# Transformer layer: gated linear and differential attention, then mixture of experts

A Trainium2 kernel in raw Bass, and a series of changes to it. Each change is traced through the code, then its result is given.

The kernel normalises 768 token rows in six tiles of 128, turns them on the tensor engine and multiplies them with six 512-column slices of `w_in`, each operand split into a high and a low part. From the products it computes a four-head gated linear attention in both directions and a four-head differential attention with rotary positions; the first shares `BODY` = 24 steps with the rotary work of the second. Both results are normalised per head, gated or scaled, multiplied by `w_out` and added to `X`; a second norm, a router and 16 experts with gathered rows follow. The sync engine loads weights, the tensor engine writes `ps`, and the scalar, vector and gpsimd engines share the elementwise work. Named semaphores order the engines with cumulative counts, and a `Chain` on the scalar, vector and gpsimd engines counts increments so that `own` can wait for that engine's earlier marked instructions.

## The inputs

The reference program's inputs, by name, type and shape:

~~~text
x_prompt: float32 [1, 256, 1024]
x_sample: float32 [1, 512, 1024]
norm1_g: float32 [1, 1024]
w_in: float32 [1, 1024, 3104]
gla_wg_f: float32 [1, 16, 256]
gla_bg_f: float32 [1, 256]
gla_wg_b: float32 [1, 16, 256]
gla_bg_b: float32 [1, 256]
gla_norm_g: float32 [1, 128]
qk_norm_q: float32 [1, 64]
qk_norm_k: float32 [1, 64]
lambda_q1: float32 [1, 64]
lambda_k1: float32 [1, 64]
lambda_q2: float32 [1, 64]
lambda_k2: float32 [1, 64]
diff_norm_g: float32 [1, 128]
w_out: float32 [1, 1024, 1024]
norm2_g: float32 [1, 1024]
w_router: float32 [1, 1024, 16]
w_gate: float32 [1, 16, 1024, 2048]
w_up: float32 [1, 16, 1024, 2048]
w_down: float32 [1, 16, 2048, 1024]
~~~

## The kernel

This version passes the check below. Parts that the changes do not touch are left out, as marked.

~~~python
from contextlib import ExitStack
import numpy as np
import concourse.bass as bass
from concourse import mybir
from concourse.alu_op_type import AluOpType as ALU
ACT = mybir.ActivationFunctionType
F32 = mybir.dt.float32
F32R = mybir.dt.float32r
U32 = mybir.dt.uint32
AX_X = mybir.AxisListType.X
P = 128
D = 1024
KD = D // P
T_PROMPT, T_SAMPLE = 256, 512
TOK = T_PROMPT + T_SAMPLE
NT = TOK // P
GROUPS = ((0, 2), (2, 4))
HEADS = 4
DK, DV = 64, 128
RANK = 16
CHUNK = 64
NCH = TOK // CHUNK
SL = 512
C_QK, C_V, C_OG, C_LR = 0, 512, 1024, 1536
C_DQ, C_DK, C_DV = 1568, 2080, 2592
SLICES = (C_QK, C_V, C_DQ, C_DV, C_DK, C_OG)
FIRST = 2
BODY = 4 * NT
EPS = 1e-6
TAU = 16.0
LAM_INIT = 0.2
NE = 16
FE = 2 * D
CAP_P, CAP_S = 2 * T_PROMPT // NE, 2 * T_SAMPLE // NE
CAP = CAP_P + CAP_S
FS = 512
NS = FE // FS
FC = FS // P
NQ = NE * NS
RAW = 8
CONV = 4
AHEAD = 3
TW = 2048
def rotary(i):
    if not 0 <= i < BODY or (i // NT) % 2:
        return None
    return i // NT // 2 * NT + i % NT
# ... lines 48 to 62 left out
def evacuated_by(kind):
    return {"dqk": "dve", "gate": "both"}.get(kind, "act")
def weight_plan():
    order = []
    for q in range(NQ):
        order += [("g", q, 0), ("g", q, 1), ("u", q, 0), ("u", q, 1)]
        if q >= 1:
            order += [("d", q - 1, 0), ("d", q - 1, 1)]
    return order + [("d", NQ - 1, 0), ("d", NQ - 1, 1)]
class Chain:
    def __init__(self, eng, sem):
        self.eng, self.sem, self.n, self.base = eng, sem, 0, 0
    def mark(self, ins):
        self.n += 1
        return ins.then_inc(self.sem, 1)
    def own(self):
        self.eng.wait_ge(self.sem, self.base + self.n)
    def link(self, ins):
        self.mark(ins)
        self.own()
def build(nc, a, y_prompt, y_sample, h2_dram):
    ctx = ExitStack()
    with ctx:
        def sb(name, shape, dt=F32):
            return ctx.enter_context(nc.sbuf_tensor(name, shape, dt))
        def sem(name):
            return ctx.enter_context(nc.semaphore(name))
        ps = ctx.enter_context(nc.psum_tensor("ps", [P, 8, 512], F32))
# ... lines 91 to 93 left out
        def at(name, off, shape, dt=F32):
            return nc.alloc_sbuf_tensor_at(name, shape, dt, offset=origin + off)
# ... lines 96 to 110 left out
        Q = at("Q", 65536, [P, HEADS, TOK])
        K = at("K", 77824, [P, HEADS, TOK])
        V = at("V", 90112, [P, NT, SL])
        VD = at("VD", 102400, [P, NT, SL])
        QT = at("QT", 114688, [P, HEADS, TOK])
        KT = at("KT", 126976, [P, HEADS, TOK])
        OA = at("OA", 65536, [P, HEADS, NT, DV])
        OG = at("OG", 77824, [P, NT, SL])
        OD = at("OD", 90112, [P, NT, SL])
        MTl = at("MTl", 114688, [P, NT, KD, P], F32R)
        X = at("X", 139264, [P, NT, D])
# ... lines 122 to 166 left out
        XE = at("XE", 188416, [P, D])
# ... lines 168 to 223 left out
        UNITS = tile_plan()
        NCONST = 17
        def unit_of(kind, s, t):
            return UNITS.index((kind, s, t))
        def slice_end(n):
            last = ("qk", 3, 1) if n == 0 else ("tok", n, NT - 1) if ("tok", n, 0) in UNITS else ("dqk", n, NT - 1)
            return UNITS.index(last) + 1
        def freed_count(u):
            who = evacuated_by(UNITS[u][0])
            if who == "both":
                return (s_zb, s_absz)[UNITS[u][2]], 2 * UNITS[u][1] + 2
            n = sum(evacuated_by(k[0]) == who for k in UNITS[:u + 1])
            return {"dve": s_free_d, "act": s_free_a}[who], n
        LR_COPIED = freed_count(unit_of("lr", 0, 1))
        n_free_a = sum(evacuated_by(k[0]) == "act" for k in UNITS)
        n_free_d = sum(evacuated_by(k[0]) == "dve" for k in UNITS)
        TILES = weight_plan()
        NTI = len(TILES)
        assert NTI % RAW == 0 and NTI % CONV == 0
        place = {t: n for n, t in enumerate(TILES)}
        def tile_used(kind, q):
            return s_used, place[kind, q, 1] + 1
        ATT = [(g, h, t) for g in range(2) for t in range(GROUPS[g][1]) for h in range(HEADS)]
        block = ctx.enter_context(nc.Block())
        @block.sync
        def _(sp):
            def load_rows(t):
                src = a["x_prompt"][0] if t < 2 else a["x_sample"][0]
                r = t if t < 2 else t - 2
                sp.dma_start(X[:, t, :], src[r * P:(r + 1) * P, :]).then_inc(s_x[t], 16)
            def load_slice(n):
                src = a["w_in"][0][:, SLICES[n]:SLICES[n] + SL].rearrange("(k p) n -> p k n", p=P)
                sp.dma_start(slice_raw[n % 2][:], src).then_inc(s_win[n % 2], 16)
            load_rows(0)
            load_rows(1)
# ... lines 259 to 264 left out
            with nc.allow_non_contiguous_dma(reason="256 gate biases, one a partition and head"):
                sp.dma_start(bg[0:DK, :], a["gla_bg_f"][0].rearrange("(h d) -> d h", d=DK)).then_inc(s_const, 16)
                sp.dma_start(bg[DK:P, :], a["gla_bg_b"][0].rearrange("(h d) -> d h", d=DK)).then_inc(s_const, 16)
            sp.dma_start(tabs[:].rearrange("p a b c -> p (a b c)"), a["rot"]).then_inc(s_const, 16)
            sp.dma_start(scanm[:], a["scan_mask"]).then_inc(s_const, 16)
            sp.dma_start(pmask[:].rearrange("p a b -> p (a b)"), a["pair_mask"]).then_inc(s_const, 16)
            sp.dma_start(og_gain[:, 0, :], a["gla_norm_g"][0:1, :].broadcast_to([P, DV])).then_inc(s_const, 16)
            sp.dma_start(og_gain[:, 1, :], a["diff_norm_g"][0:1, :].broadcast_to([P, DV])).then_inc(s_const, 16)
            for m, name in enumerate(("lambda_q1", "lambda_k1", "lambda_q2", "lambda_k2")):
                sp.dma_start(lamv[:, m, :], a[name][0:1, :].broadcast_to([P, DK])).then_inc(s_const, 16)
# ... lines 275 to 279 left out
            for n in range(2, len(SLICES)):
                sp.wait_ge(s_unit, slice_end(n - 2))
                load_slice(n)
            def load_w_out(f):
                sp.dma_start(slice_raw[f][:], a["w_out"][0][:, f * SL:(f + 1) * SL]
                             .rearrange("(k p) n -> p k n", p=P)).then_inc(s_wout[f], 16)
            sp.wait_ge(s_unit, slice_end(len(SLICES) - 2))
            load_w_out(0)
            sp.wait_ge(s_unit, len(UNITS))
            for t in range(NT):
                load_rows(t)
# ... lines 291 to 294 left out
            def load_tile(n):
                kind, q, part_ = TILES[n]
                e, s = q // NS, q % NS
                rows, cols = (slice(s * FS + part_ * 256, s * FS + part_ * 256 + 256), slice(0, D)) \
                    if kind == "d" else (slice(part_ * 512, part_ * 512 + 512), slice(s * FS, (s + 1) * FS))
                src = a[{"g": "w_gate", "u": "w_up", "d": "w_down"}[kind]][0][e, rows, cols]
                sp.dma_start(raw[:, n % RAW, :].rearrange("p (k c) -> p k c", k=2 if kind == "d" else 4),
                             src.rearrange("(k p) c -> p k c", p=P)).then_inc(s_land[n % RAW], 16)
            for t in range(NT):
                if t == NT - 2:
# ... lines 305 to 321 left out
        def _(pool):
# ... lines 323 to 326 left out
            pool.dma_start(wg[RANK:2 * RANK, :, DK:P], a["gla_wg_b"][0].rearrange("r (h d) -> r h d", h=HEADS))\
                .then_inc(s_wg, 16)
            pool.memset(eps[:], EPS).then_inc(s_eps, 1)
            ch.link(pool.memset(states[:], 0.0))
            pool.memset(Ssb[:], 0.0).then_inc(s_zero, 1)
            def swap_halves(v):
# ... lines 333 to 336 left out
                B = tabs[:, 2 * s + 1, pos, :]
# ... lines 338 to 340 left out
                for lo, hi in ((0, 32), (32, 0)):
                    pool.tensor_tensor(o3[:, :, lo:lo + 32], y3[:, :, hi:hi + 32],
                                       B[:, lo:lo + 32].unsqueeze(1).broadcast_to([P, 8, 32]),
                                       ALU.mult).then_inc(s_swap, 1)
            def last_minus(h):
                pool.wait_ge(s_mid, h + 1)
                pool.tensor_tensor(zT2[:].rearrange("p (n c) -> p n c", n=NCH),
                                   blast[:].unsqueeze(2).broadcast_to([P, NCH, CHUNK]),
                                   cum[:].rearrange("p (n c) -> p n c", n=NCH), ALU.subtract).then_inc(s_dlast, 1)
            def state_factors(h):
                pool.wait_ge(s_e4, h + 1)
                pool.tensor_tensor(khat[:], khat[:], K[:, h, :], ALU.mult).then_inc(s_kh, 1)
            def inter_queries(h):
                pool.wait_ge(s_e3, h + 1)
                pool.tensor_tensor(qhat[:], qhat[:], Q[:, h, :], ALU.mult).then_inc(s_qh, 1)
            last_minus(0)
            state_factors(0)
# ... lines 358 to 369 left out
            def gather(e):
                if e >= 1:
                    pool.wait_ge(s_xtp, 2 * e)
                pool.indirect_dma_start(out=XE[0:CAP, :], out_offset=None, in_=h2_dram,
                                        in_offset=bass.IndirectOffsetOnAxis(ap=gidx[0:CAP, e:e + 1], axis=0))\
                    .then_inc(s_gat, 16)
# ... lines 376 to 398 left out
        def _(pe):
            def bank(b):
                return ps[:, b, :]
            def turn_norm(t):
                pe.wait_ge(s_hn1, t + 1)
                if t >= 2:
                    pe.wait_ge(s_ht_d, 2 * (t - 1))
                for k in range(KD):
                    mm = pe.transpose(ps[:, 4 + 2 * (t % 2) + k // 4, (k % 4) * P:(k % 4 + 1) * P],
                                      hn[:, t % 2, k * P:(k + 1) * P], ident[:])
                    if k % 4 == 3:
                        mm.then_inc(s_tr1, 1)
            def three(out, lh, ll, rh, rl, k):
                pe.matmul(out, lh, rh, start=(k == 0), stop=False)
                pe.matmul(out, ll, rh, start=False, stop=False)
                return pe.matmul(out, lh, rl, start=False, stop=(k == KD - 1))
            def slice_ready(n, k):
                pe.wait_ge(s_wih, KD * n + k + 1)
                pe.wait_ge(s_wil, KD * n + k + 1)
            def unit(kind, s, t):
# ... lines 419 to 453 left out
                else:
                    for k in range(KD):
                        if t == 0:
                            slice_ready(s, k)
                        mm = three(bank(b), HTh[:, k, t * P:(t + 1) * P], HTl[:, t, k, :],
                                   wih[:, k, :], slice_low[s % 2][:, k, :], k)
                mm.then_inc(s_unit, 1)
            def scores(h, g):
                t0, n = GROUPS[g]
# ... lines 463 to 475 left out
            def turn_keys(h, g):
                t0, n = GROUPS[g]
                if g == 0:
                    pe.wait_ge(s_kh, h + 1)
                    pe.wait_ge(s_pred, 2 * h + 1)
                for t in range(n):
                    mm = pe.transpose(ps[:, 6 + g, t * P:(t + 1) * P],
                                      khat[:, (t0 + t) * P:(t0 + t + 1) * P], ident[:])
                mm.then_inc(s_kt, 1)
# ... lines 485 to 548 left out
            for i in range(len(ATT) + 4):
# ... lines 550 to 570 left out
                if i >= 4:
# ... lines 572 to 580 left out
                    mm.then_inc(s_pv, 1)
            def turn(src, b0, done):
                for k in range(KD):
                    mm = pe.transpose(ps[:, b0 + k // 4, (k % 4) * P:(k % 4 + 1) * P], src(k), ident[:])
                    if k % 4 == 3:
                        mm.then_inc(done, 1)
            for t in range(NT + 3):
                if t < NT:
# ... lines 589 to 636 left out
            def turn_rows(e, half):
                if half == 0:
                    pe.wait_ge(s_gat, 16 * (e + 1))
                else:
                    pe.wait_ge(s_xtl, 2 * e + 1)
                for k in range(4 * half, 4 * half + 4):
                    mm = pe.transpose(ps[:, 7, (k % 4) * CAP:(k % 4 + 1) * CAP],
                                      XE[0:CAP, k * P:(k + 1) * P], ident[0:CAP, 0:CAP])
                mm.then_inc(s_xtp, 1)
            def products(out, parts, rhs_h, rhs_l, first, last):
                hi, lo = parts
                pe.matmul(out, hi, rhs_h, start=first, stop=False)
                pe.matmul(out, lo, rhs_h, start=False, stop=False)
                return pe.matmul(out, hi, rhs_l, start=False, stop=last)
# ... lines 651 to 673 left out
            def turn_hidden(q):
                pe.wait_ge(s_hid, q + 1)
                if q >= 1:
                    pe.wait_ge(s_gtl, q)
                for f in range(FC):
                    mm = pe.transpose(ps[:, 6, f * CAP:(f + 1) * CAP], hid[0:CAP, f * P:(f + 1) * P],
                                      ident[0:CAP, 0:CAP])
                mm.then_inc(s_hT, 1)
            def down(q):
                pe.wait_ge(s_gtl, q + 1)
                if q % NS == 0 and q >= NS:
                    pe.wait_ge(s_y, 2 * (q // NS))
                use_tile(place["d", q, 0])
                use_tile(place["d", q, 1])
# ... lines 688 to 704 left out
                if turns:
                    turn_rows(e + 1, 1)
                if q >= 1:
                    down(q - 1)
            turn_hidden(NQ - 1)
            down(NQ - 1)
        @block.scalar
        def _(act):
            ch = Chain(act, s_act)
            act.preload_act_table_set("sqrt_and_others")
            act.dma_start(gnorm1[:], a["norm1_g"][0:1, :].broadcast_to([P, D])).then_inc(s_first, 16)
            act.dma_start(ident[:], a["ident"]).then_inc(s_first, 16)
            def root(out, sums, done):
                act.activation(out, sums, ACT.Sqrt, scale=1.0 / D, bias=eps[:, 0:1]).then_inc(done, 1)
            def high_parts(n):
                if n >= 1:
                    act.wait_ge(s_unit, slice_end(n - 1))
                act.wait_ge(s_win[n % 2], 16 * (n // 2 + 1))
                for k in range(KD):
                    act.copy(wih[:, k, :], slice_raw[n % 2][:, k, :]).then_inc(s_wih, 1)
            def norm_root(t):
                act.wait_ge(s_x[t], 16)
                ch.link(act.activation(junk1[:], X[:, t, :], ACT.Square, accum_out=st[:, t:t + 1]))
                root(st[:, 16 + t:17 + t], st[:, t:t + 1], s_rt1)
            def norm_turned(t):
                for f in range(2):
                    act.wait_ge(s_tr1, 2 * t + f + 1)
                    act.copy(HTh[:, 4 * f:4 * f + 4, t * P:(t + 1) * P],
                             ps[:, 4 + 2 * (t % 2) + f, :].rearrange("p (k c) -> p k c", k=4)).then_inc(s_ht_a, 1)
            def copy_unit(kind, s, t):
                u = unit_of(kind, s, t)
                b = u % 4
                act.wait_ge(s_unit, u + 1)
                if kind == "qk":
                    t0, n = (0, T_PROMPT) if t == 0 else (T_PROMPT, T_SAMPLE)
# ... lines 740 to 755 left out
            def squares(i):
                v = rotary(i)
                act.wait_ge(s_unit, unit_of("dqk", FIRST + i // NT, i % NT) + 1)
                if v >= 2:
                    act.wait_ge(s_t1, v - 1)
                    act.wait_ge(s_swap, 2 * (v - 1))
                act.activation(yr[v % 2][:], ps[:, unit_of("dqk", FIRST + i // NT, i % NT) % 4, :], ACT.Square)\
                    .then_inc(s_sq, 1)
            def root_qk(v):
                b8 = 8 * (v % 2)
                act.wait_ge(s_sumq, v + 1)
                out = st[:, 40 + b8:48 + b8]
                ch.link(act.activation(out, st[:, 24 + b8:32 + b8], ACT.Ln, scale=1.0 / DK, bias=eps[:, 0:1]))
                act.activation(out, out, ACT.Exp, scale=-0.5).then_inc(s_rtq, 1)
            def softplus(h):
                if h >= 1:
                    act.wait_ge(s_kt, 2 * h)
                for g, (t0, n) in enumerate(GROUPS):
                    if g == 0:
                        act.wait_ge(s_unit, unit_of("gate", h, 0) + 1)
                    else:
                        act.wait_ge(s_zb, 2 * h + 1)
                    act.activation(zT2[:, t0 * P:(t0 + n) * P], ps[:, unit_of("gate", h, g) % 4, 0:n * P], ACT.Abs,
                                   bias=bg[:, h:h + 1]).then_inc(s_absz, 1)
                act.wait_ge(s_absz, 2 * h + 2)
                ch.link(act.activation(zT2[:], zT2[:], ACT.Exp, scale=-1.0))
                act.activation(zT2[:], zT2[:], ACT.Ln, bias=1.0).then_inc(s_sp, 1)
            def factors(h):
                act.wait_ge(s_dmid, h + 1)
                if h >= 1:
                    act.wait_ge(s_u, 2 * h)
                ch.mark(act.activation(qtil[:], zT1[:], ACT.Exp, scale=1.0 / TAU))
                act.activation(ktil[:], zT1[:], ACT.Exp, scale=-1.0 / TAU).then_inc(s_e1, 1)
                act.wait_ge(s_dlast, h + 1)
                act.activation(khat[:], zT2[:], ACT.Exp, scale=1.0 / TAU).then_inc(s_e4, 1)
            def inter_factors(h):
                act.wait_ge(s_mid, h + 1)
                if h >= 1:
                    act.wait_ge(s_o, 2 * h)
                act.activation(qhat[:], cum[:], ACT.Exp, scale=1.0 / TAU).then_inc(s_e3, 1)
                act.activation(decay[:], blast[:], ACT.Exp, scale=1.0 / TAU).then_inc(s_dec, 1)
            def keys_copied(h, g):
                t0, n = GROUPS[g]
                act.wait_ge(s_kt, 2 * h + g + 1)
                act.copy(khT[:, t0:t0 + n, :], ps[:, 6 + g, 0:n * P].rearrange("p (t c) -> p t c", t=n))\
                    .then_inc(s_ktc, 1)
            def out_copied(h, g):
                t0, n = GROUPS[g]
                act.wait_ge(s_o, 2 * h + g + 1)
                act.copy(OA[:, h, t0:t0 + n, :], ps[:, 4 + g, 0:n * P].rearrange("p (t c) -> p t c", t=n))\
                    .then_inc(s_oc, 1)
            act.wait_ge(s_eps, 1)
            norm_root(0)
            norm_root(1)
            high_parts(0)
            norm_turned(0)
            norm_turned(1)
            for t in range(2, NT):
                norm_root(t)
            act.preload_act_table_set("natural_log_exp_and_others")
            act.wait_ge(s_wlr, 16)
            act.copy(wlrh[:], wlr[:]).then_inc(s_lrh, 1)
            for c in range(4):
                norm_turned(c + 2)
                copy_unit("qk", c, 0)
            for c in range(4):
                if c == 3:
                    high_parts(1)
                copy_unit("qk", c, 1)
            copy_unit("lr", 0, 0)
            copy_unit("lr", 0, 1)
            act.wait_ge(s_lamd, 1)
            act.activation(nlam[:, 2:4], nlam[:, 0:2], ACT.Exp).then_inc(s_lame, 1)
            for t in range(NT):
                if t == NT - 1:
# ... lines 831 to 837 left out
            for i in range(BODY):
# ... lines 839 to 852 left out
                if t == 0:
                    keys_copied(h, 0)
                    keys_copied(h, 1)
                if t == 1 and h + 1 < HEADS:
                    softplus(h + 1)
                if t == 3 and h + 1 < HEADS:
                    factors(h + 1)
                if t == 4:
                    out_copied(h, 0)
                    out_copied(h, 1)
                    if h + 1 < HEADS:
                        inter_factors(h + 1)
            act.wait_ge(s_free_a, n_free_a)
            act.activation(OG[:], OG[:], ACT.Silu).then_inc(s_ego, 1)
            act.preload_act_table_set("natural_log_exp_and_others")
            def wout_high_part(f, k):
                act.wait_ge(s_wout[f], 16)
                act.copy(wout_high[f][:, k, :], slice_raw[f][:, k, :]).then_inc(s_woh, 1)
            for i in range(len(ATT) + 4):
                if i < len(ATT):
                    g, h, t = ATT[i]
# ... lines 874 to 877 left out
                    for m in range(2):
                        act.activation(prob[i % 3][:, m, 0:n], ps[:, 2 * (i % 3) + m, 0:n], ACT.Exp,
                                       bias=st[:, 56 + 2 * (i % 2) + m:57 + 2 * (i % 2) + m],
                                       accum_out=st[:, 60 + 2 * (i % 2) + m:61 + 2 * (i % 2) + m]).then_inc(s_p, 1)
                if 1 <= i <= len(ATT):
                    v = i - 1
# ... lines 884 to 886 left out
                    if v >= 2:
                        act.wait_ge(s_wt, v - 1)
                    act.mul(wmix[v % 2][:, 0:n], prob[v % 3][:, 1, 0:n], st[:, 164 + b:165 + b]).then_inc(s_cm, 1)
                if 3 <= i < len(ATT) + 3:
                    v = i - 3
# ... lines 892 to 896 left out
                             .rearrange("p (t c) -> p t c", t=n)).then_inc(s_wtc, 1)
                if i >= 4:
                    v = i - 4
                    g, h, t = ATT[v]
                    act.wait_ge(s_pv, v + 1)
                    act.copy(OD[:, GROUPS[g][0] + t, h * DV:(h + 1) * DV], ps[:, 7, 0:DV]).then_inc(s_pvc, 1)
                if 6 <= i < 6 + 2 * KD and i % 2 == 0:
                    wout_high_part(0, (i - 6) // 2)
            act.wait_ge(s_hs, 1)
            act.activation(st[:, 112:160], st[:, 112:160], ACT.Sqrt).then_inc(s_rte, 1)
            act.wait_ge(s_s, len(ATT))
            for k in range(KD):
                wout_high_part(1, k)
            for t in range(NT + 2):
                if t < NT:
                    for f in range(2):
                        act.wait_ge(s_mt, 2 * t + f + 1)
                        act.copy(HTh[:, 4 * f:4 * f + 4, t * P:(t + 1) * P],
                                 ps[:, f, :].rearrange("p (k c) -> p k c", k=4)).then_inc(s_mta, 1)
                if 1 <= t <= NT:
                    v = t - 1
                    act.wait_ge(s_x1, 2 * (v + 1))
                    ch.link(act.activation(junk[:], X[:, v, :], ACT.Square, accum_out=st[:, v:v + 1]))
                    root(st[:, 16 + v:17 + v], st[:, v:v + 1], s_rt2)
                if t >= 2:
                    v = t - 2
                    act.wait_ge(s_tr2, 2 * v + 1)
                    if v >= 2:
                        act.wait_ge(s_lg, v - 1)
                    act.copy(h2T[v % 2][:, 0:4, :],
                             ps[:, 2, :].rearrange("p (k c) -> p k c", k=4)).then_inc(s_h2a, 1)
            act.wait_ge(s_lmx, 1)
            act.activation(st[:, 64:160], st[:, 64:160], ACT.Exp).then_inc(s_lex, 1)
            def split(n):
                act.wait_ge(s_land[n % RAW], 16 * (n // RAW + 1))
                if n >= CONV:
                    act.wait_ge(s_used, n - CONV + 1)
                act.copy(wh[:, n % CONV, :], raw[:, n % RAW, :]).then_inc(s_wh, 1)
            def xt_copy(e, half):
                act.wait_ge(s_xtp, 2 * e + (half + 1))
                act.copy(XTh[e % 2][:, 4 * half:4 * half + 4, :],
                         ps[:, 7, 0:4 * CAP].rearrange("p (k c) -> p k c", k=4)).then_inc(s_xth, 1)
# ... lines 939 to 947 left out
            def turned(q):
                act.wait_ge(s_hT, q + 1)
                act.copy(gTh[:], ps[:, 6, 0:FC * CAP].rearrange("p (f c) -> p f c", f=FC)).then_inc(s_gth, 1)
# ... lines 951 to 973 left out
        def _(dve):
            ch = Chain(dve, s_dve)
            def low_parts(n):
                for k in range(KD):
                    dve.wait_ge(s_wih, KD * n + k + 1)
                    dve.tensor_tensor(slice_low[n % 2][:, k, :], slice_raw[n % 2][:, k, :],
                                      wih[:, k, :].bitcast(F32), ALU.subtract).then_inc(s_wil, 1)
            def normed(t):
                dve.wait_ge(s_rt1, t + 1)
                ch.link(dve.reciprocal(st[:, 16 + t:17 + t], st[:, 16 + t:17 + t]))
                if t >= 2:
                    dve.wait_ge(s_tr1, 2 * (t - 1))
                dve.scalar_tensor_tensor(hn[:, t % 2, :], X[:, t, :], st[:, 16 + t:17 + t], gnorm1[:],
                                         ALU.mult, ALU.mult).then_inc(s_hn1, 1)
            def norm_low(t):
                for f in range(2):
                    dve.wait_ge(s_ht_a, 2 * t + f + 1)
                    dve.tensor_tensor(HTl[:, t, 4 * f:4 * f + 4, :],
                                      ps[:, 4 + 2 * (t % 2) + f, :].rearrange("p (k c) -> p k c", k=4),
                                      HTh[:, 4 * f:4 * f + 4, t * P:(t + 1) * P].bitcast(F32),
                                      ALU.subtract).then_inc(s_ht_d, 1)
            by_chunk = lambda x: x[:].rearrange("p (n c) -> p n c", n=NCH)
            def below_zero(h):
                if h >= 1:
                    dve.wait_ge(s_sc, 2 * h)
                for g in (1, 0):
                    t0, n = GROUPS[g]
                    if g == 1:
                        dve.wait_ge(s_unit, unit_of("gate", h, 1) + 1)
                    else:
                        dve.wait_ge(s_absz, 2 * h + 1)
                    dve.tensor_scalar(zT1[:, t0 * P:(t0 + n) * P], ps[:, unit_of("gate", h, g) % 4, 0:n * P], bg[:, h:h + 1], 0.0,
                                      ALU.add, ALU.min).then_inc(s_zb, 1)
            def sums(h):
                dve.wait_ge(s_sp, h + 1)
                dve.wait_ge(s_zb, 2 * h + 2)
                ch.link(dve.tensor_tensor(zT2[:], zT1[:], zT2[:], ALU.subtract))
                if h >= 1:
                    dve.wait_ge(s_e3, h)
                    dve.wait_ge(s_dlast, h)
                dve.tensor_tensor_scan(cum[0:DK], scanm[0:DK], zT2[0:DK], 0.0, ALU.mult, ALU.add)
                dve.tensor_tensor_scan(cum[DK:P, ::-1], scanm[DK:P, ::-1], zT2[DK:P, ::-1], 0.0,
                                       ALU.mult, ALU.add).then_inc(s_cum, 1)
                dve.wait_ge(s_cum, h + 1)
                if h >= 1:
                    dve.wait_ge(s_dec, h)
                dve.tensor_copy(bmid[0:DK], by_chunk(cum)[0:DK, :, CHUNK // 2 - 1])
                dve.tensor_copy(bmid[DK:P], by_chunk(cum)[DK:P, :, CHUNK // 2])
                dve.tensor_copy(blast[0:DK], by_chunk(cum)[0:DK, :, CHUNK - 1])
                dve.tensor_copy(blast[DK:P], by_chunk(cum)[DK:P, :, 0]).then_inc(s_mid, 1)
                dve.wait_ge(s_mid, h + 1)
                dve.tensor_tensor(by_chunk(zT1), by_chunk(cum), bmid[:].unsqueeze(2).broadcast_to([P, NCH, CHUNK]),
                                  ALU.subtract).then_inc(s_dmid, 1)
            def score_factors(h):
                dve.wait_ge(s_e1, h + 1)
                dve.tensor_tensor(qtil[:], qtil[:], Q[:, h, :], ALU.mult).then_inc(s_qt, 1)
                dve.tensor_tensor(ktil[:], ktil[:], K[:, h, :], ALU.mult).then_inc(s_qt, 1)
            def mask(h, g):
                t0, n = GROUPS[g]
                dve.wait_ge(s_sc, 2 * h + g + 1)
                if h >= 1 and g == 0:
                    dve.wait_ge(s_o, 2 * h)
                for d in range(2):
                    src = ps[:, (6 if g == 0 else 4) + d, 0:n * P]
                    last = dve.copy_predicated(Ssb[:, t0:t0 + n, :],
                                               pmask[:, d, :].unsqueeze(1).broadcast_to([P, n, P]),
                                               src.rearrange("p (t c) -> p t c", t=n))
                    if d == 0:
                        ch.link(last)
                last.then_inc(s_pred, 1)
            def carry(h, g):
                t0, n = GROUPS[g]
                dve.wait_ge(s_u, 2 * h + g + 1)
                dve.wait_ge(s_dec, h + 1)
                c0, nc_ = 2 * t0, 2 * n
                for m in range(nc_ - 1):
                    for d, c, nxt in ((0, c0 + m, c0 + m + 1), (1, c0 + nc_ - 1 - m, c0 + nc_ - 2 - m)):
                        r = slice(d * DK, (d + 1) * DK)
                        t = c // 2 - t0
                        b = (4 if g == 0 else 6) + c % 2
                        last = dve.scalar_tensor_tensor(states[r, nxt, :], states[r, c, :], decay[r, c:c + 1],
                                                        ps[r, b, t * P:(t + 1) * P], ALU.mult, ALU.add)
                    if m < nc_ - 2:
                        ch.link(last)
                last.then_inc(s_st, 1)
            def sum_squares(v):
                b8 = 8 * (v % 2)
                dve.wait_ge(s_sq, v + 1)
                dve.tensor_reduce(st[:, 24 + b8:32 + b8], yr[v % 2][:].rearrange("p (m c) -> p m c", m=8),
                                  AX_X, ALU.add).then_inc(s_sumq, 1)
            def rope_add(v):
                dve.wait_ge(s_swap, 2 * (v + 1))
                dve.wait_ge(s_t1, v + 1)
                dve.tensor_tensor(t1[v % 3][:], t1[v % 3][:], t2[:], ALU.add).then_inc(s_rope, 1)
            def scaled(i):
                v = rotary(i)
                s, t = v // NT, v % NT
                pos = t if t < 2 else t - 2
                b8 = 8 * (v % 2)
                u = unit_of("dqk", FIRST + i // NT, i % NT)
                root, sums, work = st[:, 40 + b8:48 + b8], st[:, 24 + b8:32 + b8], st[:, 168 + b8:176 + b8]
                dve.wait_ge(s_rtq, v + 1)
                ch.link(dve.scalar_tensor_tensor(work, sums, DK * EPS, root, ALU.add, ALU.mult))
                ch.link(dve.scalar_tensor_tensor(work, work, -0.5 / DK, root, ALU.mult, ALU.mult))
                ch.link(dve.scalar_tensor_tensor(root, work, 1.5, root, ALU.add, ALU.mult))
                dve.tensor_tensor(yr[v % 2][:].rearrange("p (m c) -> p m c", m=8),
                                  ps[:, u % 4, :].rearrange("p (m c) -> p m c", m=8),
                                  st[:, 40 + b8:48 + b8].unsqueeze(2).broadcast_to([P, 8, DK]),
                                  ALU.mult).then_inc(s_free_d, 1)
                dve.wait_ge(s_free_d, v + 1)
                if v >= 3:
                    dve.wait_ge(s_unit, unit_of("rope", 0, v - 3) + 1)
                dve.tensor_tensor(t1[v % 3][:].rearrange("p (m c) -> p m c", m=8),
                                  yr[v % 2][:].rearrange("p (m c) -> p m c", m=8),
                                  tabs[:, 2 * s, pos, :].unsqueeze(1).broadcast_to([P, 8, DK]),
                                  ALU.mult).then_inc(s_t1, 1)
            dve.wait_ge(s_first, 32)
            normed(0)
# ... lines 1092 to 1107 left out
            for s in range(2):
                for ab in range(2):
                    m = 2 * s + ab
                    dve.tensor_tensor(tabs[:, m, :, :], tabs[:, m, :, :],
                                      gains[:, m, :].unsqueeze(1).broadcast_to([P, 4, DK]),
                                      ALU.mult).then_inc(s_tab, 1)
            ch.mark(dve.tensor_tensor_reduce(lamv[:, 0, :], lamv[:, 0, :], lamv[:, 1, :], 1.0, 0.0,
                                             ALU.mult, ALU.add, nlam[:, 0:1]))
            dve.tensor_tensor_reduce(lamv[:, 2, :], lamv[:, 2, :], lamv[:, 3, :], 1.0, 0.0,
                                     ALU.mult, ALU.add, nlam[:, 1:2]).then_inc(s_lamd, 1)
            ch.mark(dve.tensor_scalar(og_gain[:, 1, :], og_gain[:, 1, :], 1.0 - LAM_INIT, None, ALU.mult))
            dve.wait_ge(s_lame, 1)
# ... lines 1120 to 1127 left out
            for i in range(BODY):
# ... lines 1129 to 1132 left out
                v = rotary(i)
                if v is not None:
                    sum_squares(v)
                if rotary(i - 1) is not None:
                    rope_add(rotary(i - 1))
                if t == NT - 1 and h + 1 < HEADS:
                    low_parts(FIRST + h + 1)
                if v is not None:
                    scaled(i)
                if t == 1:
                    if h + 1 < HEADS:
                        below_zero(h + 1)
                    carry(h, 0)
                    carry(h, 1)
                if t == 2 and h + 1 < HEADS:
                    sums(h + 1)
                if t == 4 and h + 1 < HEADS:
                    score_factors(h + 1)
            hsums = st[:, 64:112].rearrange("p (t m) -> p t m", t=NT)
            roots = st[:, 112:160].rearrange("p (t m) -> p t m", t=NT)
            heads = lambda x: x.rearrange("p (h c) -> p h c", h=HEADS)
            def rows(m, t):
                return OA[:, :, t, :] if m == 0 else heads(OD[:, t, :])
            def head_squares(m, t):
                ch.link(dve.tensor_tensor(heads(square[m][:]), rows(m, t), rows(m, t), ALU.mult))
            def head_sums(m, t):
                ch.mark(dve.tensor_reduce(hsums[:, t, 4 * m:4 * m + 4], heads(square[m][:]), AX_X, ALU.add))
            def head_gain(m, t):
                ch.mark(dve.tensor_tensor(rows(m, t), rows(m, t),
                                          og_gain[:, m, :].unsqueeze(1).broadcast_to([P, HEADS, DV]), ALU.mult))
            def head_gate(m, t):
                ch.own()
                ch.mark(dve.tensor_tensor(rows(m, t), rows(m, t), heads(OG[:, t, :]), ALU.mult))
            def beside(i):
                if i == 0:
                    dve.wait_ge(s_oc, 2 * HEADS)
                    dve.wait_ge(s_ego, 1)
                if i < 4 * NT:
                    t = i // 4
                    ch.own()
                    (head_squares, head_sums, head_gain, head_gate)[i % 4](0, t)
                if i >= 8 and (i - 8) % 4 == 0:
                    t = (i - 8) // 4
                    dve.wait_ge(s_pvc, 4 * (t + 1))
                    head_squares(1, t)
                    head_sums(1, t)
                    head_gain(1, t)
            def wout_low_part(f, k):
                dve.wait_ge(s_woh, KD * f + k + 1)
                dve.tensor_tensor(wout_low[f][:, k, :], slice_raw[f][:, k, :], wout_high[f][:, k, :].bitcast(F32),
                                  ALU.subtract).then_inc(s_wol, 1)
            for i in range(len(ATT) + 2):
# ... lines 1185 to 1192 left out
                if 1 <= i <= len(ATT):
# ... lines 1194 to 1199 left out
                    dve.tensor_tensor(st[:, 164 + b:165 + b], st[:, 161 + b:162 + b], nlam[:, 0:1],
                                      ALU.mult).then_inc(s_c, 1)
                if i >= 2:
                    v = i - 2
# ... lines 1204 to 1206 left out
                    dve.scalar_tensor_tensor(wmix[v % 2][:, 0:n], prob[v % 3][:, 0, 0:n],
                                             st[:, 160 + b:161 + b], wmix[v % 2][:, 0:n],
                                             ALU.mult, ALU.add).then_inc(s_w, 1)
                if 1 <= i <= len(ATT):
                    beside(i - 1)
                if 8 <= i < 8 + 2 * KD and i % 2 == 0:
                    wout_low_part(0, (i - 8) // 2)
            for t in (NT - 2, NT - 1):
                ch.own()
                beside(4 * t + 8)
            ch.own()
            dve.tensor_scalar(st[:, 112:160], st[:, 64:112], 1.0 / DV, EPS, ALU.mult, ALU.add).then_inc(s_hs, 1)
            dve.wait_ge(s_rte, 1)
            ch.link(dve.reciprocal(st[:, 112:160], st[:, 112:160]))
            def scale_heads(t):
                for m in range(2):
                    dve.tensor_tensor(rows(m, t), rows(m, t),
                                      roots[:, t, 4 * m:4 * m + 4].unsqueeze(2).broadcast_to([P, HEADS, DV]),
                                      ALU.mult).then_inc(s_mix, 1)
            scale_heads(0)
            for t in range(NT + 2):
                if t + 1 < NT:
                    scale_heads(t + 1)
# ... lines 1230 to 1239 left out
                if 1 <= t <= NT:
                    v = t - 1
                    for f in range(2):
                        u = 2 * v + f
                        dve.wait_ge(s_op, u + 1)
                        if f == 0:
                            dve.wait_ge(s_x[v], 32)
                        x = X[:, v, f * 512:(f + 1) * 512]
                        dve.tensor_tensor(x, x, ps[:, 4 + u % 3, :], ALU.add).then_inc(s_x1, 1)
                    dve.wait_ge(s_rt2, v + 1)
                    ch.link(dve.reciprocal(st[:, 16 + v:17 + v], st[:, 16 + v:17 + v]))
                    if v == 0:
                        dve.wait_ge(s_late, 16)
                    if v >= 2:
                        dve.wait_ge(s_h2w[v % 2], 16 * (v // 2))
                        dve.wait_ge(s_tr2, 2 * (v - 1))
                    dve.scalar_tensor_tensor(hn[:, v % 2, :], X[:, v, :], st[:, 16 + v:17 + v], gnorm2[:],
                                             ALU.mult, ALU.mult).then_inc(s_hn2, 1)
                if t >= 2:
                    v = t - 2
# ... lines 1260 to 1292 left out
            ch.mark(dve.tensor_copy(pidx[0:CAP_P, :], ps[0:CAP_P, 0, 16:16 + NE]))
            dve.tensor_copy(gate[0:CAP, :], ps[0:CAP, 0, 32:32 + NE]).then_inc(s_route, 1)
            def split(n):
                dve.wait_ge(s_wh, n + 1)
                dve.tensor_tensor(wl[:, n % CONV, :], raw[:, n % RAW, :], wh[:, n % CONV, :].bitcast(F32),
                                  ALU.subtract).then_inc(s_wl, 1)
            def xt_copy(e, half):
                dve.wait_ge(s_xth, 2 * e + (half + 1))
                dve.tensor_tensor(XTl[e % 2][:, 4 * half:4 * half + 4, :],
                                  ps[:, 7, 0:4 * CAP].rearrange("p (k c) -> p k c", k=4),
                                  XTh[e % 2][:, 4 * half:4 * half + 4, :].bitcast(F32), ALU.subtract).then_inc(s_xtl, 1)
            def turned(q):
                dve.wait_ge(s_gth, q + 1)
                dve.tensor_tensor(gTl[:], ps[:, 6, 0:FC * CAP].rearrange("p (f c) -> p f c", f=FC),
                                  gTh[:].bitcast(F32), ALU.subtract).then_inc(s_gtl, 1)
# ... lines 1308 to 1327 left out
_INPUTS = ("x_prompt", "x_sample", "norm1_g", "w_in", "gla_wg_f", "gla_bg_f", "gla_wg_b", "gla_bg_b",
           "gla_norm_g", "qk_norm_q", "qk_norm_k", "lambda_q1", "lambda_k1", "lambda_q2", "lambda_k2",
           "diff_norm_g", "w_out", "norm2_g", "w_router", "w_gate", "w_up", "w_down")
def shape_constants():
# ... lines 1332 to 1335 left out
    A = np.concatenate([cos, cos], 1).reshape(4, P, DK).transpose(1, 0, 2)
    B = np.concatenate([-sin, sin], 1).reshape(4, P, DK).transpose(1, 0, 2)
# ... lines 1338 to 1347 left out
def kernel(**inputs):
# ... lines 1349 to 1354 left out
    for name, x in data.items():
        arrays[f"in_{name}"] = x
        aps[name] = nc.dram_tensor(f"in_{name}", x.shape, mybir.dt.from_np(x.dtype), kind="ExternalInput").ap()
    y_prompt = nc.dram_tensor("y_prompt", (1, T_PROMPT, D), F32, kind="ExternalOutput").ap()
    y_sample = nc.dram_tensor("y_sample", (1, T_SAMPLE, D), F32, kind="ExternalOutput").ap()
    h2 = nc.dram_tensor("h2_rows", (TOK, D), F32, kind="Internal").ap()
# ... lines 1361 to 1364 left out
~~~

## The check

Each version is built for the chip and then run in the instruction-level simulator with its race detector on. The run must end, and the outputs must be finite and agree with the reference within bounds. A version can fail by a data race (a PSUM bank conflict among them), a semaphore race, a deadlock, NaN or inf, wrong values, a read of memory that it has not written, or a refusal by the build. The simulator fills memory that was never written with NaN and refuses most reads of bytes that still belong to an earlier tile.

## Change 1, to the kernel above

This one passes the check and is taken as given; a later change starts from it.

~~~diff
--- before.py
+++ after.py
@@ -711,11 +711,12 @@
         @block.scalar
         def _(act):
             ch = Chain(act, s_act)
-            act.preload_act_table_set("sqrt_and_others")
+            act.preload_act_table_set("natural_log_exp_and_others")
             act.dma_start(gnorm1[:], a["norm1_g"][0:1, :].broadcast_to([P, D])).then_inc(s_first, 16)
             act.dma_start(ident[:], a["ident"]).then_inc(s_first, 16)
-            def root(out, sums, done):
-                act.activation(out, sums, ACT.Sqrt, scale=1.0 / D, bias=eps[:, 0:1]).then_inc(done, 1)
+            def root(out, sums, width, done):
+                ch.link(act.activation(out, sums, ACT.Ln, scale=1.0 / width, bias=eps[:, 0:1]))
+                act.activation(out, out, ACT.Exp, scale=-0.5).then_inc(done, 1)
             def high_parts(n):
                 if n >= 1:
                     act.wait_ge(s_unit, slice_end(n - 1))
@@ -725,7 +726,7 @@
             def norm_root(t):
                 act.wait_ge(s_x[t], 16)
                 ch.link(act.activation(junk1[:], X[:, t, :], ACT.Square, accum_out=st[:, t:t + 1]))
-                root(st[:, 16 + t:17 + t], st[:, t:t + 1], s_rt1)
+                root(st[:, 16 + t:17 + t], st[:, t:t + 1], D, s_rt1)
             def norm_turned(t):
                 for f in range(2):
                     act.wait_ge(s_tr1, 2 * t + f + 1)
@@ -764,9 +765,7 @@
             def root_qk(v):
                 b8 = 8 * (v % 2)
                 act.wait_ge(s_sumq, v + 1)
-                out = st[:, 40 + b8:48 + b8]
-                ch.link(act.activation(out, st[:, 24 + b8:32 + b8], ACT.Ln, scale=1.0 / DK, bias=eps[:, 0:1]))
-                act.activation(out, out, ACT.Exp, scale=-0.5).then_inc(s_rtq, 1)
+                root(st[:, 40 + b8:48 + b8], st[:, 24 + b8:32 + b8], DK, s_rtq)
             def softplus(h):
                 if h >= 1:
                     act.wait_ge(s_kt, 2 * h)
@@ -812,7 +811,6 @@
             norm_turned(1)
             for t in range(2, NT):
                 norm_root(t)
-            act.preload_act_table_set("natural_log_exp_and_others")
             act.wait_ge(s_wlr, 16)
             act.copy(wlrh[:], wlr[:]).then_inc(s_lrh, 1)
             for c in range(4):
@@ -903,7 +901,7 @@
                 if 6 <= i < 6 + 2 * KD and i % 2 == 0:
                     wout_high_part(0, (i - 6) // 2)
             act.wait_ge(s_hs, 1)
-            act.activation(st[:, 112:160], st[:, 112:160], ACT.Sqrt).then_inc(s_rte, 1)
+            root(st[:, 112:160], st[:, 112:160], 1, s_rte)
             act.wait_ge(s_s, len(ATT))
             for k in range(KD):
                 wout_high_part(1, k)
@@ -917,7 +915,7 @@
                     v = t - 1
                     act.wait_ge(s_x1, 2 * (v + 1))
                     ch.link(act.activation(junk[:], X[:, v, :], ACT.Square, accum_out=st[:, v:v + 1]))
-                    root(st[:, 16 + v:17 + v], st[:, v:v + 1], s_rt2)
+                    root(st[:, 16 + v:17 + v], st[:, v:v + 1], D, s_rt2)
                 if t >= 2:
                     v = t - 2
                     act.wait_ge(s_tr2, 2 * v + 1)
@@ -980,7 +978,6 @@
                                       wih[:, k, :].bitcast(F32), ALU.subtract).then_inc(s_wil, 1)
             def normed(t):
                 dve.wait_ge(s_rt1, t + 1)
-                ch.link(dve.reciprocal(st[:, 16 + t:17 + t], st[:, 16 + t:17 + t]))
                 if t >= 2:
                     dve.wait_ge(s_tr1, 2 * (t - 1))
                 dve.scalar_tensor_tensor(hn[:, t % 2, :], X[:, t, :], st[:, 16 + t:17 + t], gnorm1[:],
@@ -1071,11 +1068,7 @@
                 pos = t if t < 2 else t - 2
                 b8 = 8 * (v % 2)
                 u = unit_of("dqk", FIRST + i // NT, i % NT)
-                root, sums, work = st[:, 40 + b8:48 + b8], st[:, 24 + b8:32 + b8], st[:, 168 + b8:176 + b8]
                 dve.wait_ge(s_rtq, v + 1)
-                ch.link(dve.scalar_tensor_tensor(work, sums, DK * EPS, root, ALU.add, ALU.mult))
-                ch.link(dve.scalar_tensor_tensor(work, work, -0.5 / DK, root, ALU.mult, ALU.mult))
-                ch.link(dve.scalar_tensor_tensor(root, work, 1.5, root, ALU.add, ALU.mult))
                 dve.tensor_tensor(yr[v % 2][:].rearrange("p (m c) -> p m c", m=8),
                                   ps[:, u % 4, :].rearrange("p (m c) -> p m c", m=8),
                                   st[:, 40 + b8:48 + b8].unsqueeze(2).broadcast_to([P, 8, DK]),
@@ -1215,9 +1208,8 @@
                 ch.own()
                 beside(4 * t + 8)
             ch.own()
-            dve.tensor_scalar(st[:, 112:160], st[:, 64:112], 1.0 / DV, EPS, ALU.mult, ALU.add).then_inc(s_hs, 1)
+            dve.tensor_scalar(st[:, 112:160], st[:, 64:112], 1.0 / DV, None, ALU.mult).then_inc(s_hs, 1)
             dve.wait_ge(s_rte, 1)
-            ch.link(dve.reciprocal(st[:, 112:160], st[:, 112:160]))
             def scale_heads(t):
                 for m in range(2):
                     dve.tensor_tensor(rows(m, t), rows(m, t),
@@ -1247,7 +1239,6 @@
                         x = X[:, v, f * 512:(f + 1) * 512]
                         dve.tensor_tensor(x, x, ps[:, 4 + u % 3, :], ALU.add).then_inc(s_x1, 1)
                     dve.wait_ge(s_rt2, v + 1)
-                    ch.link(dve.reciprocal(st[:, 16 + v:17 + v], st[:, 16 + v:17 + v]))
                     if v == 0:
                         dve.wait_ge(s_late, 16)
                     if v >= 2:
~~~

## Change 2, on top of change 1

~~~diff
--- before.py
+++ after.py
@@ -901,7 +901,7 @@
                 if 6 <= i < 6 + 2 * KD and i % 2 == 0:
                     wout_high_part(0, (i - 6) // 2)
             act.wait_ge(s_hs, 1)
-            root(st[:, 112:160], st[:, 112:160], 1, s_rte)
+            act.activation(st[:, 112:160], st[:, 112:160], ACT.Sqrt).then_inc(s_rte, 1)
             act.wait_ge(s_s, len(ATT))
             for k in range(KD):
                 wout_high_part(1, k)
~~~

The scalar engine's step between `s_hs` and `s_rte` becomes a single Sqrt over `st[:, 112:160]` in place of the call to `root`. Two things are to be checked: whether the activations around this Sqrt each run with a table set that holds their function, and whether `st[:, 112:160]` holds the inverse root, EPS included, when `scale_heads` multiplies by it.

Before this step the printed scalar loop runs Exp over the scores; after it come copies, then Square, Ln and Exp in the second norm. Exp and Ln belong to other sets than the one anchored on Sqrt. The Trainium skill (ScalarE: Activation LUTs) states that a back-end pass puts a table load before every activation that needs one, and that copy is in every set. Each function so runs with its own table, at the price of table switches.

The vector engine writes `st[:, 112:160]` as `st[:, 64:112]` times `1.0 / DV`, with `None` where EPS once stood, and raises `s_hs`. The Sqrt has neither scale nor bias, so it leaves the root of the plain mean square m. After `dve.wait_ge(s_rte, 1)` no reciprocal follows; `scale_heads` multiplies `rows(m, t)` by `roots` at once.

Each head row is thus multiplied by √m in place of 1/√(m + EPS), wrong by about a factor m. `OA` holds unnormalised attention sums, so that factor is whatever mean square those sums have, and it passes into the rows added to `X`. The missing EPS is a second fault, of size 1e-6 beside m.

Verdict: it gives wrong values.

Result: the version gave wrong values.

~~~text
output 0 (1, 256, 1024): relative error 8.796e+03 (under 2e-2 is asked for); farthest at (0, 139, 941): -13380196.0 for -329.3669738769531
output 1 (1, 512, 1024): relative error 9.044e+03 (under 2e-2 is asked for); farthest at (0, 152, 611): -13809823.0 for -118.57999420166016
~~~

## Change 3, to the kernel above

~~~diff
--- before.py
+++ after.py
@@ -812,7 +812,6 @@
             norm_turned(1)
             for t in range(2, NT):
                 norm_root(t)
-            act.preload_act_table_set("natural_log_exp_and_others")
             act.wait_ge(s_wlr, 16)
             act.copy(wlrh[:], wlr[:]).then_inc(s_lrh, 1)
             for c in range(4):
~~~

The change removes the scalar engine's preload of `natural_log_exp_and_others` that stood between the last `norm_root` and the copy into `wlrh`. Two things are to be checked: whether each later Exp and Ln, from `nlam` and `softplus` on, still runs with a table set that holds it, and whether the copies into `wlrh` and in `copy_unit` give the same values under the set then active.

The removed line carries no `then_inc` and names no buffer, so no semaphore count and no operand changes. The first printed activation afterwards that needs another anchor than sqrt is the Exp into `nlam[:, 2:4]`, then come the Exp and Ln in `softplus` and `root_qk`. The Trainium skill (ScalarE: Activation LUTs) states that a back-end pass puts a load before every activation that needs one. The kernel already leans on that pass: the Sqrt between `s_hs` and `s_rte` follows Exps under `natural_log_exp_and_others`, and the Exp over `st[:, 64:160]` follows the Sqrts of `s_rt2`, neither with a printed preload in between. Each later Exp and Ln therefore gets a set that holds it.

`act.copy(wlrh[:], wlr[:])` now runs with `sqrt_and_others` still active. The same page lists copy among the cheap functions present in every set. A copy applies no fitted curve that depends on the set's anchor, so `wlrh` and the copies of `copy_unit` receive the same values.

Verdict: it passes the check.

Result: the version passed the check.

## Change 4, to the kernel above

~~~diff
--- before.py
+++ after.py
@@ -980,7 +980,6 @@
                                       wih[:, k, :].bitcast(F32), ALU.subtract).then_inc(s_wil, 1)
             def normed(t):
                 dve.wait_ge(s_rt1, t + 1)
-                ch.link(dve.reciprocal(st[:, 16 + t:17 + t], st[:, 16 + t:17 + t]))
                 if t >= 2:
                     dve.wait_ge(s_tr1, 2 * (t - 1))
                 dve.scalar_tensor_tensor(hn[:, t % 2, :], X[:, t, :], st[:, 16 + t:17 + t], gnorm1[:],
~~~

The change removes the linked in-place reciprocal of `st[:, 16 + t:17 + t]` from `normed`, so the multiply into `hn` follows the wait on `s_rt1`. Two things are to be checked: whether that wait alone orders the read of `st[:, 16 + t:17 + t]` after its last write, and whether the value `norm_root` leaves there is the factor by which `X` must be multiplied.

`norm_root(t)` ends with `root(st[:, 16 + t:17 + t], st[:, t:t + 1], s_rt1)`, whose single Sqrt raises `s_rt1` by one on completion. The calls come in the order t = 0 to 5, and the scalar queue is strict first in, first out, so a count of `t + 1` means that the root of tile t is written. Each t has its own column. `dve.wait_ge(s_rt1, t + 1)` stands before the multiply, and the Sqrt is now the column's last write, so the read is ordered.

The Square leaves the row's sum of squares in `st[:, t:t + 1]`; Sqrt with `scale=1.0 / D` and bias `eps` leaves r, the root of mean square plus EPS. `scalar_tensor_tensor` multiplies `X` by this column and by `gnorm1`, with `ALU.mult` both times. A norm needs 1/r there, and no printed instruction between Sqrt and multiply inverts it.

Each row of `hn` becomes `X` * r * `gnorm1`, off by r². `turn_norm` hands these rows to `HTh` and `HTl` for the `w_in` products, and the Silu gate over `OG` does not cancel a row factor, so the outputs hold wrong values.

Verdict: it gives wrong values.

Result: the version gave wrong values.

~~~text
output 0 (1, 256, 1024): relative error 2.021e-01 (under 2e-2 is asked for); farthest at (0, 228, 1004): 429.6502380371094 for -227.03070068359375
output 1 (1, 512, 1024): relative error 1.936e-01 (under 2e-2 is asked for); farthest at (0, 332, 437): -190.36074829101562 for 514.9179077148438
~~~
